# A change to a kernel

A Trainium2 kernel in raw Bass. Each change is traced through the code before it is run; then its result is given, and at the end why.

## The inputs

From the reference program:

~~~python
D_MODEL = 1024
BATCH = 1
SEQ = 512
DEPTH = 1
DEC_BATCH = 8
DEC_SEQ = 8
PAST_LEN = 4096
PAGE_SIZE = 128
EPS = 1e-6
D_FF = ((8 * D_MODEL // 3 + 127) // 128) * 128
GLA_WIDTH = D_MODEL // 2
GLA_HEADS = 4
GLA_DV = GLA_WIDTH // GLA_HEADS
GLA_DK = GLA_DV // 2
GLA_QK_WIDTH = GLA_HEADS * GLA_DK
GLA_GATE_RANK = 16
GLA_TAU = 16.0
GLA_CHUNK = 16
S5_WIDTH = D_MODEL - GLA_WIDTH
S5_P = 16
S5_GROUPS = S5_WIDTH // S5_P
S5_N = 64
S5_DT_MIN = 0.001
S5_DT_MAX = 0.1
MIX_WIDTH = GLA_WIDTH + S5_WIDTH
CROSS_HEADS = 4
CROSS_DH = D_MODEL // CROSS_HEADS
MEM_LEN = 256
IN_SIZES = (GLA_QK_WIDTH, GLA_QK_WIDTH, GLA_WIDTH, GLA_GATE_RANK, GLA_WIDTH, S5_WIDTH)
IN_WIDTH = sum(IN_SIZES)
SPLIT_POINTS = tuple(int(s) for s in np.cumsum(IN_SIZES)[:-1])
kernel_name = "hymba_gla_s5_macaron_decode_step"
~~~

The reference program's inputs, by name, type and shape:

~~~text
x_prompt: float32 [1, 512, 1024]
x_sample: float32 [8, 8, 1024]
state_gla: float32 [1, 8, 4, 64, 128]
state_s5_re: float32 [1, 8, 32, 64]
state_s5_im: float32 [1, 8, 32, 64]
cache_mem_k: float32 [1, 8, 256, 4, 256]
cache_mem_v: float32 [1, 8, 256, 4, 256]
mem_prompt: float32 [1, 256, 1024]
g_ffn1: float32 [1, 1024]
w_ffn1_gu: float32 [1, 1024, 5632]
w_ffn1_down: float32 [1, 2816, 1024]
g_mix: float32 [1, 1024]
w_in: float32 [1, 1024, 2064]
w_gla_gate: float32 [1, 16, 256]
b_gla_gate: float32 [1, 256]
g_gla_out: float32 [1, 128]
s5_lambda_re: float32 [1, 32, 64]
s5_lambda_im: float32 [1, 32, 64]
s5_log_dt: float32 [1, 32]
s5_b_re: float32 [1, 32, 64, 16]
s5_b_im: float32 [1, 32, 64, 16]
s5_c_re: float32 [1, 32, 16, 64]
s5_c_im: float32 [1, 32, 16, 64]
s5_d: float32 [1, 32, 16]
s5_w_glu: float32 [1, 32, 16, 16]
s5_b_glu: float32 [1, 32, 16]
w_out: float32 [1, 1024, 1024]
g_cross: float32 [1, 1024]
g_mem: float32 [1, 1024]
w_cq: float32 [1, 1024, 1024]
w_ckv: float32 [1, 1024, 2048]
w_co: float32 [1, 1024, 1024]
g_ffn2: float32 [1, 1024]
w_ffn2_gu: float32 [1, 1024, 5632]
w_ffn2_down: float32 [1, 2816, 1024]
g_final: float32 [1024]
~~~

## The kernel

This version passes the check below. Parts that the changes do not touch are left out, as marked.

~~~python
import math
from contextlib import ExitStack
import concourse.bass as bass
from concourse import mybir
F32 = mybir.dt.float32
F32R = mybir.dt.float32r
I32 = mybir.dt.int32
ALU = mybir.AluOpType
ACT = mybir.ActivationFunctionType
AX = mybir.AxisListType.X
P = 128
D = 1024
KD = D // P
TP, NB, BT = 512, 8, 8
TS = NB * BT
T = TP + TS
TH = T // 2
NT = (T + P - 1) // P
F = 2816
FT = F // P
FGROUPS = (8, 8, 6)
# ... lines 22 to 27 left out
G, N5, P5 = 32, 64, 16
L5 = 8
# ... lines 30 to 38 left out
MW = 10752
# ... lines 40 to 42 left out
def hymba_kernel(nc, A, O, consts):
    with ExitStack() as ctx:
# ... lines 45 to 50 left out
        def S(name):
            if name not in sems:
                sems[name] = ctx.enter_context(nc.semaphore(name))
            return sems[name]
# ... lines 55 to 65 left out
        xh = sb("xh", [P, KD, T], F32R)
        xl = sb("xl", [P, KD, T], F32R)
# ... lines 68 to 74 left out
        sq = sb("sq", [P, 2, T])
# ... lines 76 to 80 left out
        AR = sb("AR", [P, 16 * T + MW])
        PR = AR[:, 0:16 * T].rearrange("p (f t) -> p f t", t=T)
        MM = AR[:, 16 * T:16 * T + MW]
        def view(base, at, *dims):
            n = 1
            for d in dims:
                n *= d
            v = base[:, at:at + n]
            if len(dims) == 1:
                return v
            names = "abcd"[:len(dims)]
            return v.rearrange(f"p ({' '.join(names)}) -> p {' '.join(names)}",
                               **{k: d for k, d in zip(names[1:], dims[1:])})
        PS = ctx.enter_context(nc.psum_tensor("PS", [P, 8, 512], F32))
        def bank(b, *dims, at=0, rows=P):
            n = 1
            for d in dims:
                n *= d
            v = PS[0:rows, :, :].rearrange("p b n -> p (b n)")[:, b * 512 + at:b * 512 + at + n]
            if len(dims) == 1:
                return v
            names = "abcd"[:len(dims)]
            return v.rearrange(f"p ({' '.join(names)}) -> p {' '.join(names)}",
                               **{k: d for k, d in zip(names[1:], dims[1:])})
        zb = gua[:, 1:3, :]
        QP = view(Hs, 0, 2, T)
        KS = PR[:, 6:8, :]
        TOT = {1: zb, 2: gs.rearrange("p (f n) -> p f n", f=2), 4: view(MM, 10384, 2, T // 4), 8: view(MM, 8896, 2, T // 8),
# ... lines 109 to 128 left out
        CA = view(MM, 0, G, L5 + 1, P5)
        tc = view(MM, 4608, G, C5P)
        sg = view(MM, 6656, G, C5P)
        sm = view(cst, C_SCAN, 15, G)
        x0 = view(MM, 9776, NB, G)
        s1 = view(MM, 10032, NB, G)
# ... lines 135 to 137 left out
        bU, bV, BV, Bb = (view(AR, 512 * i, G, P5) for i in range(4))
        cU, cV = (view(AR, 2048 + 512 * i, G, P5) for i in range(2))
        pr, pi = (view(AR, 3072 + 288 * i, G, L5 + 1) for i in range(2))
        prr, pir = (view(AR, 3648 + 256 * i, G, L5) for i in range(2))
        x0s = view(AR, 4160, NB, G)
        dd = AR[0:P5, 4416:4416 + G]
        prep = AR[:, 4448:5120]
        WT = view(AR, 5120, G, L5, P5)
# ... lines 146 to 173 left out
        PT = view(AR, 8 * T, H, 2, TP)
        KB = [view(Hs, 2048 * i, 2, D) for i in range(4)]
        KB += [view(Xs, 4096, 2, D), view(Xs, 6144, 2, D), KB[0], KB[1]]
        VB = [KB[2], KB[3], KB[4], KB[5], view(MM, 0, 2, D), view(MM, 2048, 2, D), view(AR, 2048, 2, D), KB[4]]
        KBT = [[view(Hs, 8192, 2, M), view(Hs, 8704, 2, M), view(AR, 8704, 2, M), view(MM, 10240, 2, M)],
               [view(Xs, 2048 + 512 * i, 2, M) for i in range(4)]]
        pp = view(Xs, 0, H, M)
        att = view(Xs, 1024, 16)
        os = view(Xs, 1040, 2, M)
        attd = view(Xs, 1552, 16)
        ppd = view(Xs, 8192, 2, M)
        qz = view(MM, 8192, KD, NB, 4 * BT)
        PTz = view(AR, 0, 2, H, NB, 4 * BT)
# ... lines 187 to 193 stand in the diff
        kept = [view(acc, 0, 2, TH), view(cst, C_SCAN + 15 * G, 2, TH)]
        sum3 = view(MM, 10240, HK, P)
        sums124 = bank(4, 3, HK * P)
        e1, e2, e4, e5 = (sq[:, i // 2, i % 2 * TH:i % 2 * TH + TH] for i in range(4))
        A11, A12, S1, S2, S4, A22, S3 = range(7)
        def operand(v, j, low):
            if j >= A22:
                return (xl if low else xh)[:, 0:HK, TH + P * (j - A22):TH + P * (j - A22 + 1)]
            return view(ARr, 16 * T + 1024 * (5 * (v % 2) + j) + 512 * low, HK, P)
# ... lines 203 to 212 left out
        groups = []
# ... lines 214 to 241 left out
        FIRST_UNIT = [0]
# ... lines 243 to 249 left out
        def after(v):
# ... lines 251 to 268 left out
        x_hi, x_lo = S("x_hi"), S("x_lo")
        acc_zero = S("acc_zero")
        ss, rt, r_ready = S("ss"), S("rt"), S("r_ready")
        g_scaled, g_act, hid, hid_hi, hid_lo = (S(n) for n in (
            "g_scaled", "g_act", "hid", "hid_hi", "hid_lo"))
        gla_out, s5_out, kv_out = S("gla_out"), S("s5_out"), S("kv_out")
# ... lines 275 to 281 stand in the diff
            return 3 * r if r <= 4 else 12 + 2 * (r - 4)
        block = ctx.enter_context(nc.Block())
        class Mark:
            def __init__(self, eng):
                self.eng, self.n = eng, {}
            def __call__(self, ins, name, by=1):
                ins.then_inc(S(name), by)
# ... lines 289 to 293 left out
        def _(e):
# ... lines 295 to 297 left out
            def parameters(i):
                with nc.allow_non_contiguous_dma(reason="16-column rows of w_in, small parameters"):
                    if i == 1:
# ... lines 301 to 303 left out
                        e.dma_start(sm[:, 0, :], A["s5_log_dt"].broadcast_to([P, G])).then_inc(S("d_s5"), 16)
# ... lines 305 to 356 left out
            for n in range(4, groups[W_O]["n0"] + 4):
# ... lines 358 to 371 left out
                if 0 <= s0 < L5:
                    e.wait_ge(S("tt_zero"), 1)
                    e.wait_ge(S("dve_points"), POINT["ktd_ok"])
                    for s in (s0, s0 + 1):
                        e.dma_start(TT[P5 * s:P5 * s + P5, :, P5 * s:P], Kt[:, :, 0:P - P5 * s]).then_inc(S("tt_in"), 16)
                if n == groups[KV]["n0"] + 5:
# ... lines 378 to 380 left out
                    e.wait_ge(S("dve_points"), POINT["s1o_ok"])
# ... lines 382 to 411 left out
        def _(e):
# ... lines 413 to 417 left out
            def sums(m):
# ... lines 419 to 423 left out
                for k in range(KD - 1 if m == 4 else KD):
# ... lines 425 to 427 left out
                    e.tensor_tensor(acc[:, 0:T], acc[:, 0:T], sq[:, k % 2, :], ALU.add).then_inc(acc_ready, 1)
            mark = Mark(e)
            TTT, TSC = e.tensor_tensor, e.tensor_scalar
            def own(ins):
                mark(ins, "pool_own")
            def point(ins, value):
                ins.then_inc(S("pool_points"), 1)
                e.wait_ge(S("pool_points"), value)
            def mul(o, a, b):
                own(TTT(o, a, b, ALU.mult))
# ... lines 438 to 453 left out
            def times(o_r, o_i, a_r, a_i, b_r, b_i, u, v):
                mul(u, a_r, b_r)
                mul(v, a_i, b_i)
                own(TTT(o_r, u, v, ALU.subtract))
                mul(u, a_r, b_i)
                mul(v, a_i, b_r)
                own(TTT(o_i, u, v, ALU.add))
            def one_col(t, j):
                return t[:, :, j:j + 1].rearrange("p g a -> p (g a)")
            def wide(t, n):
                return t[:, :, None].broadcast_to([P, G, n])
            def s5_chain():
                dt, dr, th, mag, r8, sn, cs, lr, li, t0, t1, t2, fr, fi = (sm[:, i, :] for i in range(14))
                e.wait_ge(S("prep_in"), 4)
# ... lines 468 to 491 left out
            def s5_parameters():
                dt, dr, th, mag, r8, sn, cs, lr, li, t0, t1, t2, fr, fi = (sm[:, i, :] for i in range(14))
# ... lines 494 to 507 left out
                for w in (1, 2, 4):
                    times(pr[:, :, w + 1:2 * w + 1], pi[:, :, w + 1:2 * w + 1], pr[:, :, 1:w + 1], pi[:, :, 1:w + 1],
                          pr[:, :, w:w + 1].broadcast_to([P, G, w]), pi[:, :, w:w + 1].broadcast_to([P, G, w]),
                          view(prep, 0, G, w), view(prep, 256, G, w))
                for d, src in ((prr, pr), (pir, pi)):
                    own(e.tensor_copy(d, src[:, :, 0:L5][:, :, ::-1]))
                e.wait_ge(S("d_s5"), 16 * 12)
                own(TSC(bV[0:64], bV[0:64], -1.0, None, ALU.mult))
                tb = view(prep, 0, G, P5)
                mul(Bb, bU, wide(fr, P5))
                mul(tb, bV, wide(fi, P5))
                own(TTT(Bb, Bb, tb, ALU.add))
# ... lines 520 to 540 stand in the diff
                    times(t0, t1, cs, sn, cs, sn, t2, dr)
                    mul(t2, t0, t0)
                    mul(dr, t1, t1)
                    own(TTT(t2, t2, dr, ALU.add))
# ... lines 545 to 568 stand in the diff
                    e.wait_ge(S("hi_ok"), 4 * v + 1)
                    TTT(operands(v, A11, 2, 1), raw[:, n % 4, :].rearrange("p (s x) -> p s x", s=2),
                        operands(v, A11, 2, 0).bitcast(F32), ALU.subtract).then_inc(S("lo_a"), 1)
                    e.wait_ge(S("hi_ok"), 4 * v + 4)
                    TTT(operand(v, A22, 1), raw[:, (n + 1) % 4, 512:1024].rearrange("p (k n) -> p k n", k=HK),
                        operand(v, A22, 0).bitcast(F32), ALU.subtract).then_inc(S("lo_a"), 1)
            plain_lows(0)
            s5_chain()
            plain_lows(1)
            e.wait_ge(S("pr_done"), 7 * FIRST_FFN2)
# ... lines 579 to 587 stand in the diff
            point(TSC(PR[:, 4:6, :], PR[:, 4:6, :], DK ** -0.5, None, ALU.mult), POINT["q_ok"])
            e.wait_ge(S("cst_in"), 48)
            e.wait_ge(S("u2_ok"), 3)
            e.wait_ge(S("u2_a"), 2)
            point(TTT(keep5, sm[:, 4, :][:, :, None].broadcast_to([P, G, C5P]),
                chunk_keep[:, None, :].broadcast_to([P, G, C5P]), ALU.mult), POINT["keep_ok"])
            e.wait_ge(S("d_ok"), 5)
            e.memset(wglu, 0.0).then_inc(S("tt_zero"), 1)
            e.wait_ge(S("dve_points"), POINT["scan_ok"])
            mark(e.memset(XS[:, :, 0:1], 0.0), "xs_ends")
            mark(e.tensor_copy(XS[:, :, C5P:C5], x0.rearrange("p b g -> p g b")), "xs_ends")
# ... lines 599 to 601 left out
            e.wait_ge(S("pe_points"), POINT["s1_mm"])
# ... lines 603 to 607 left out
            for c in range(4):
                e.tensor_copy(qz[:, :, c::4, BT * c:BT * c + BT],
                              qT[:, :, TP:T].rearrange("p f (b t) -> p f b t", b=NB)[:, :, c::4, :]).then_inc(S("qz_ok"), 1)
            e.wait_ge(S("qz_ok"), 4)
            e.wait_ge(S("s_mm"), 4)
            e.memset(PTz, 0.0).then_inc(S("pool_points"), 1)
# ... lines 614 to 618 left out
        def _(e):
# ... lines 620 to 622 left out
            def dense(n, par, K, xa, xb, width=TH, parts=2, ready=None, inside=None, each=None, ahead=False):
                e.wait_ge(w_lo, seq(n) + 3)
                if not ahead:
                    e.wait_ge(ps_free, seq(n) + 1)
                b0 = 6 if ahead else 2 * par
                last = None
                for i in range(K):
                    k = i
                    if ready:
                        e.wait_ge(ready[0], ready[1] + i + 1)
                    for wi, (w, x) in enumerate(((wh, xa), (wh, xb), (wl, xa))):
                        for j in range(parts):
                            last = mm(bank(b0 + j, width), w[:, par, k * P:(k + 1) * P],
                                      x[:, k, j * width:(j + 1) * width],
                                      start=(i == 0 and wi == 0), stop=(i == K - 1 and wi == 2))
                    if inside and i == inside[1]:
                        inside[0]()
                    if each:
                        each(i)
                last.then_inc(mm_done, 1)
# ... lines 643 to 692 left out
            def s5_turn():
                e.wait_ge(S("d_s5"), 16 * 12)
                for j in range(4):
                    last = e.transpose(bank(5, P, at=j * P), nat[:, j, :], ident)
                last.then_inc(S("pe_points"), 1)
                e.wait_ge(S("x0n_in"), 64)
                for j in range(2):
                    e.transpose(bank(6, P, at=j * P), x0n[:, j, :], ident)
# ... lines 701 to 708 stand in the diff
                    for j in range(4):
                        last = e.transpose(bank(4 + r % 2, P, at=j * P), WT[:, 4 * r + j, :, :].rearrange("p s q -> p (s q)"), ident)
                    last.then_inc(S("win_mm"), 1)
                    if r == 1:
                        for i in range(8):
                            for q in range(4):
                                g = 8 * q + i
                                last = mm(PS[32 * q:32 * q + P5, 6 + i // 4, (i % 4) * P:(i % 4 + 1) * P], Bb[:, g, :],
                                          CA[:, g, 0:L5, :].rearrange("p j q -> p (j q)"), skip_group_check=True)
                        last.then_inc(S("pe_points"), 1)
            def product(v, j, b, x_h, x_l, begins=True):
                for k in range(HK):
# ... lines 721 to 724 left out
            def unit(v):
                n, first, U = units[v], v in FIRST_UNIT, u_bank(v)
# ... lines 727 to 729 left out
                if v == 0:
                    e.wait_ge(S("prep_in"), 4)
# ... lines 732 to 741 left out
                e.wait_ge(S("t1_lo"), base + HK)
                product(v, S1, 2, tok_h[:, :, 0, :], tok_l[:, :, 0, :])
                product(v, A12, 1, xh[:, hi, lo_t], xl[:, hi, lo_t])
                e.wait_ge(S("t_lo"), base + HK)
# ... lines 746 to 754 left out
            def seven_group(i, within=None, each=None):
# ... lines 756 to 758 left out
                for b in range(KD):
# ... lines 760 to 763 left out
                    dense(groups[gi]["n0"] + b, b % 2, groups[gi]["K"], yh, yl, ready=(hid_lo, groups[gi - 1]["f0"]) if b == 0 else None,
                          each=each if b == KD - 1 else None)
                    if within and b == 3:
                        within()
            dense(0, 0, KD, xh, xl, ready=(x_lo, 0), each=turn_next)
            e.wait_ge(x_ev[0], 4)
            e.wait_ge(x_ev[1], 4)
            dense(1, 1, KD, xh, xl)
# ... lines 772 to 779 stand in the diff
            dense_group(4, xh, xl)
            dense_group(5, yh, yl, ready=(hid_lo, groups[4]["f0"]))
            s5_matrices()
            def gate_rank(k0):
                if k0 == 0:
                    e.wait_ge(S("dve_points"), POINT["wzg_ok"])
# ... lines 786 to 794 left out
            def turn_u(s):
                if s == 0:
                    e.wait_ge(ps_free, seq(groups[W_IN]["n0"]) + 6)
                    e.wait_ge(S("dve_points"), POINT["zg_ok"])
# ... lines 799 to 803 left out
            def turn_u2(r):
                if r == 0:
                    e.wait_ge(S("ut_ok"), L5 // 2)
                    e.wait_ge(S("ut_v"), L5 // 2)
# ... lines 808 to 830 left out
            def s5_outputs(r):
                if r == 0:
                    e.wait_ge(S("tt_in"), 16 * L5)
# ... lines 834 to 846 left out
            def turn_z(s):
                if s == 0:
                    e.wait_ge(S("dve_points"), POINT["s1_ok"])
# ... lines 850 to 858 left out
            def turn_v(j):
                if j == 0:
                    e.wait_ge(ps_free, seq(groups[W_IN + 1]["n0"]) + 6)
                    e.wait_ge(S("dve_points"), POINT["s1o_ok"])
# ... lines 863 to 872 left out
            def glu(f):
                if f == 0:
                    e.wait_ge(S("zt_ok"), L5 // 2)
                    e.wait_ge(S("zt_a"), L5 // 2)
# ... lines 877 to 924 left out
            def level(r):
                if r == 0:
                    e.wait_ge(S("pool_points"), POINT["q_ok"])
# ... lines 928 to 930 left out
                else:
                    e.wait_ge(S("dve_points"), POINT["qp_ok"])
# ... lines 933 to 990 left out
            def decode_outputs():
# ... lines 992 to 996 left out
                e.wait_ge(S("dve_points"), POINT["qm_ok"])
# ... lines 998 to 1249 left out
        def _(e):
            mark = Mark(e)
            def conv(n):
                if n >= len(blocks) or n in sevens:
                    return
                K = blocks[n][0]["K"]
                e.wait_ge(raw_in[n % 4], 16 * (n // 4 + 1))
                e.wait_ge(mm_done, seq(n) + 1)
                e.activation(wh[:, n % 2, 0:K * P], raw[:, n % 4, 0:K * P], ACT.Copy).then_inc(w_hi, 1)
            def group(gi, body, hook=None):
                g = groups[gi]
                for i in range(g["n"]):
                    n = g["n0"] + i
                    if hook and i == 0 and gi:
                        hook()
                    if n != 1:
                        conv(n + 2)
                    if n == 0:
                        hook()
                        conv(3)
                    body(i // 2, n, i % 2)
            def norm_in(m, i, par):
# ... lines 1272 to 1274 left out
                if m == 1 and k == 0:
                    e.wait_ge(S("prep_in"), 10)
# ... lines 1277 to 1279 left out
                e.activation(sq[:, par, :], chunk(h, k), ACT.Square).then_inc(sq_ready, 1)
# ... lines 1281 to 1287 left out
            def high_gate(v):
                e.wait_ge(raw_in[units[v] % 4], 16 * (units[v] // 4 + 1))
                if v >= 2:
                    e.wait_ge(S("pr_done"), 7 * v - 11)
                e.activation(operands(v, A11, 2, 0), raw[:, units[v] % 4, :].rearrange("p (s x) -> p s x", s=2),
                             ACT.Copy).then_inc(S("hi_ok"), 1)
            def high_sums(v):
                e.wait_ge(S("sum_ok"), 4 * v + 4)
                if v >= 2:
                    e.wait_ge(S("pr_done"), 7 * v - 9)
                e.activation(operands(v, S1, 3, 0), sums124, ACT.Copy).then_inc(S("hi_ok"), 1)
            def high_last(v):
# ... lines 1300 to 1305 left out
                e.activation(operand(v, S3, 0), sum3, ACT.Copy).then_inc(S("hi_ok"), 1)
# ... lines 1307 to 1311 left out
            def tokens_high(k, base=0):
                kk = k % HK
                if k < HK:
                    e.wait_ge(S("t_sum"), base + kk + 1)
                    e.activation(tok_h[:, kk, 0, :], tok_f[:, kk, 0, :], ACT.Copy).then_inc(S("t_hi"), 1)
                else:
                    e.wait_ge(S("t_sum"), base + HK + 3 * kk + 3)
                    e.activation(tok_h[:, kk, 1:4, :], tok_f[:, kk, 1:4, :], ACT.Copy).then_inc(S("t_hi"), 1)
# ... lines 1320 to 1342 left out
            def hidden(i, n, par, g):
                if par == 0:
                    e.wait_ge(g_scaled, i + (g["f0"] + 1))
                    e.activation(act[:], gs[:], ACT.Silu).then_inc(g_act, 1)
                else:
                    e.wait_ge(hid, i + (g["f0"] + 1))
                    e.activation(chunk(yh, i), us[:], ACT.Copy).then_inc(hid_hi, 1)
            def second_half_high():
                e.wait_ge(S("kept_ok"), 2)
                for i in range(2):
                    e.activation(xh[:, 2 * i:2 * i + 2, TH:T], kept[i], ACT.Copy).then_inc(S("kept_ok"), 1)
            def seven_group(i):
                for v in range(FIRST_UNIT[i], FIRST_UNIT[i + 1]):
                    unit(v)
                hidden_high(v)
                g = groups[groups.index(seven_groups[i]) + 1]
                for b in range(KD):
# ... lines 1360 to 1367 stand in the diff
                        if b == KD - 1:
                            mark(e.activation(mst[:, 5:6], eps[:], ACT.Sqrt), "act_own")
                        e.wait_ge(ps_free, seq(n) + 3)
                        norm_in(4, b // 2, b % 2)
            def row_squares(j):
                w = min(P, T - j * P)
# ... lines 1374 to 1388 left out
            e.wait_ge(S("prep_in"), 1)
            for k in range(KD):
                xt = bank(2 + 2 * (k % 3), T)
                e.wait_ge(S("x_tr"), k + 1)
                e.activation(xh[:, k, :], xt, ACT.Copy, scale=gains[:, G_FFN1, k:k + 1]).then_inc(x_hi, 1)
# ... lines 1394 to 1408 left out
            for k in range(HK):
                gained(k, G_FFN1)
            e.wait_ge(S("xg_ok"), HK)
            for i in range(2):
                e.activation(kept[i], xg[:, 2 * i:2 * i + 2, TH:T], ACT.Copy).then_inc(S("kept_ok"), 1)
            hidden(0, 0, 0, groups[0])
            for k in range(HK):
                tokens_high(k)
            hidden(0, 1, 1, groups[0])
            conv(4)
            tokens_high(4)
            hidden(1, 2, 0, groups[0])
# ... lines 1421 to 1432 stand in the diff
            seven_group(1)
            group(4, lambda i, n, par: hidden(i, n, par, groups[4]))
            def norm1(i, n, par):
                e.wait_ge(ps_free, seq(n) + 3)
                norm_in(1, i, par)
            group(5, norm1)
# ... lines 1439 to 1449 left out
            def swap(half):
                gg = slice(16 * half, 16 * half + 16)
                e.wait_ge(S("dve_points"), POINT["scan_ok"])
                e.activation(zin[0:64, gg, :], zz[64:128, gg, :], ACT.Copy).then_inc(S("swap_a"), 1)
            def gelu(r):
                e.wait_ge(S("y_mm"), r + 1)
                for t in range(2):
                    e.activation(Y2[:, 4 * t:4 * t + 4, 64 * r:64 * r + 64].rearrange("p t (g q) -> p g t q", g=4),
                                 bank(4 + r % 4, 4, L5, P5, rows=C5)[:, :, 4 * t:4 * t + 4, :], ACT.Gelu_apprx_tanh).then_inc(S("y_g"), 1)
            def beside(b):
                if b == 4:
                    e.wait_ge(S("tt_in"), 16 * L5)
                    for s in range(0, L5, 2):
                        e.wait_ge(S("ut_mm"), s + 1)
                        e.activation(UT[:, :, s, :], bank(4 + s % 4, G, P5, rows=C5), ACT.Copy).then_inc(S("ut_ok"), 1)
# ... lines 1465 to 1482 left out
                elif b == 9:
                    e.wait_ge(S("pe_points"), POINT["z_mm"])
# ... lines 1485 to 1490 left out
                elif b in (10, 11):
                    e.wait_ge(S("dve_points"), POINT["s1_ok"])
                    for r in range(4 * b - 40, 4 * b - 36):
                        gelu(r)
                elif b == 12:
                    e.wait_ge(S("y_mm"), 8)
                    e.dma_start(mnat, A["mem_prompt"][0].rearrange("(j p) d -> p j d", p=P)).then_inc(S("mem_in"), 16)
                    for s, tiles, part in ((0, (), ()), (2, (0, 1), ()), (4, (2, 3), (0,)), (6, (4,), (1,))):
                        e.wait_ge(S("zt_mm"), s + 1)
                        e.activation(zT[:, :, s::L5], bank(4, 4, C5), ACT.Copy).then_inc(S("zt_a"), 1)
# ... lines 1501 to 1508 left out
                elif b == 13:
# ... lines 1510 to 1512 left out
                    e.wait_ge(S("dve_points"), POINT["sp_ok"])
# ... lines 1514 to 1522 left out
                elif b == 14:
                    for q in range(KD):
                        e.wait_ge(S("memt_mm"), q + 1)
                        e.activation(mh[:, q, :], bank(4 + q % 4, M), ACT.Copy, scale=gains[:, G_MEM, q:q + 1]).then_inc(S("memx_hi"), 1)
                        if q == 3:
                            e.wait_ge(S("mix_ok"), 4)
                            e.activation(zb, zt, ACT.Exp, scale=1.0 / TAU).then_inc(S("a_ok"), 1)
# ... lines 1530 to 1539 left out
            def gated(i):
# ... lines 1541 to 1557 left out
                elif i == 12:
                    e.wait_ge(S("dve_points"), POINT["oms_ok"])
# ... lines 1560 to 1580 left out
            def norm2(i, n, par):
# ... lines 1582 to 1584 left out
                if k == 4:
                    e.wait_ge(S("snew_ok"), 2 * NB)
# ... lines 1587 to 1671 left out
            e.wait_ge(S("t_lo"), 2 * HK)
# ... lines 1673 to 1691 left out
        def _(e):
            mark = Mark(e)
            TTT, TSC, STT, CP = e.tensor_tensor, e.tensor_scalar, e.scalar_tensor_tensor, e.tensor_copy
            def own(ins):
                mark(ins, "dve_own")
            def point(ins, value):
                ins.then_inc(S("dve_points"), 1)
                e.wait_ge(S("dve_points"), value)
            def conv(n):
                if n >= len(blocks) or n in sevens:
                    return
                K = blocks[n][0]["K"]
                e.wait_ge(w_hi, seq(n) + 1)
                TTT(wl[:, n % 2, 0:K * P], raw[:, n % 4, 0:K * P], wh[:, n % 2, 0:K * P].bitcast(F32), ALU.subtract).then_inc(w_lo, 1)
            def group(gi, body, hook=None, after=None):
                g = groups[gi]
                for i in range(g["n"]):
                    n = g["n0"] + i
                    if hook and i == 0:
                        if not gi:
                            conv(2)
                        hook()
                        if gi:
                            conv(n + 2)
                    e.wait_ge(mm_done, seq(n) + 3)
                    body(i // 2, n, i % 2)
                    if n == 0:
                        conv(3)
                    elif not (hook and i == 0) and n != 1:
                        conv(n + 2)
                    if after:
                        after(i // 2, n, i % 2)
# ... lines 1724 to 1727 left out
            def norm_in(m, i, par):
                k = i * 2 + par
                if m < 4:
                    e.wait_ge(x_hi, i * 2 + (8 * m + par + 1))
                    STT(chunk(xl, k), chunk(h, k), gains[:, gain_of[m], bass.ds(k, 1)], chunk(xh, k).bitcast(F32),
                        ALU.mult, ALU.subtract).then_inc(x_lo, 1)
# ... lines 1734 to 1740 left out
            def rms(m):
                if m == 0:
# ... lines 1743 to 1746 left out
                    for j in range(NT):
                        w = min(P, T - j * P)
                        TSC(xdiag[0:w, j * P:j * P + w], ident[0:w, 0:w], roots[0:w, j:j + 1], float(D), ALU.mult, ALU.mult).then_inc(S("xdiag_ok"), 1)
# ... lines 1750 to 1754 left out
            def down(g):
                def body(i, n, par):
                    k = i * 2 + par
                    hk = chunk(h, k)
                    STT(two(hk), halves(2 * par), 0.5 if g["half"] else 1.0, two(hk), ALU.mult, ALU.add).then_inc(ps_free, 1)
                return body
            def normed(g):
                def after(i, n, par):
                    e.wait_ge(ps_free, seq(n) + 3)
                    norm_in(g["norm"], i, par)
                return after if g["norm"] is not None else None
            def down_group(gi, hook=None):
                group(gi, down(groups[gi]), hook=hook, after=normed(groups[gi]))
            def raw_half(n, a):
                return raw[:, n % 4, 512 * a:512 * a + 512]
            def sum_of(j, v):
                g, u = units[v], units[v] + 1
                if j == S1:
                    e.wait_ge(raw_in[g % 4], 16 * (g // 4 + 1))
                    e.wait_ge(raw_in[u % 4], 16 * (u // 4 + 1))
                    if v:
                        e.wait_ge(S("lo_s"), 2 * v - 1)
                    ins = TTT(bank(4, 512), raw_half(u, 0), raw_half(u, 1), ALU.add)
                elif j == S2:
                    e.wait_ge(S("sum_ok"), 4 * v + 1)
                    ins = TTT(bank(5, 512), bank(4, 512), raw_half(g, 0), ALU.add)
                elif j == S3:
                    if v:
                        e.wait_ge(S("lo_s"), 2 * v)
                    ins = TTT(view(MM, 10240, 512), raw_half(g, 0), raw_half(u, 0), ALU.add)
                else:
                    e.wait_ge(S("sum_ok"), 4 * v + 2)
                    ins = TTT(bank(6, 512), bank(5, 512), raw_half(g, 1), ALU.add)
                ins.then_inc(S("sum_ok"), 1)
            def low_sums(v):
                e.wait_ge(S("hi_ok"), 4 * v + 2)
                TTT(operands(v, S1, 3, 1), sums124, operands(v, S1, 3, 0).bitcast(F32), ALU.subtract).then_inc(S("lo_s"), 1)
            def low_last(v):
                e.wait_ge(S("hi_ok"), 4 * v + 3)
                TTT(operand(v, S3, 1), sum3, operand(v, S3, 0).bitcast(F32), ALU.subtract).then_inc(S("lo_s"), 1)
            def tokens_low(k, base=0):
                kk = k % HK
                e.wait_ge(S("t_hi"), base + k + 1)
                if k < HK:
                    TTT(tok_l[:, kk, 0, :], tok_f[:, kk, 0, :], tok_hf[:, kk, 0, :], ALU.subtract).then_inc(S("t1_lo"), 1)
                else:
                    TTT(tok_l[:, kk, 1:4, :], tok_f[:, kk, 1:4, :], tok_hf[:, kk, 1:4, :], ALU.subtract).then_inc(S("t_lo"), 1)
            def token_sums(k, which=G_FFN1):
# ... lines 1803 to 1805 left out
                if k < HK:
                    e.wait_ge(S("xg_ok"), k + (1 if which == G_FFN1 else HK + 1))
                    TTT(tok_f[:, k, 0, :], xg[:, k, 0:TH], xg[:, k, TH:T], ALU.subtract).then_inc(S("t_sum"), 1)
# ... lines 1809 to 1813 left out
            def finish(v):
                e.wait_ge(S("pr_done"), 7 * v + 7)
                e.wait_ge(S("e_ok"), 4 * v + 4)
                TTT(two(us[:]), two(sq[:, 1, :]), bank(u_bank(v), TH)[:, None, :].broadcast_to([P, 2, TH]), ALU.subtract).then_inc(S("c_ok"), 1)
# ... lines 1818 to 1821 left out
            def hidden_low(v):
# ... lines 1823 to 1825 left out
                TTT(yl[:, f, :], us[:], yh[:, f, :].bitcast(F32), ALU.subtract).then_inc(hid_lo, 1)
            def unit(v):
# ... lines 1828 to 1844 left out
                TTT(two(gs[:]), two(sq[:, 0, :]), halves(1), ALU.add).then_inc(S("c_ok"), 1)
                e.wait_ge(S("c_ok"), 2 * v + 1)
                TTT(gs[:], gs[:], R[:], ALU.mult).then_inc(g_scaled, 1)
            def hidden(i, n, par, g):
                if par == 0:
                    TTT(two(gs[:]), halves(6 if n == 2 else 0), two(R[:]), ALU.mult).then_inc(g_scaled, 1)
                    e.wait_ge(g_scaled, i + (g["f0"] + 1))
                    e.sem_inc(ps_free, 1)
                else:
                    TTT(two(us[:]), halves(2), two(R[:]), ALU.mult).then_inc(ps_free, 1)
                    e.wait_ge(ps_free, seq(n) + 3)
                    e.wait_ge(g_act, i + (g["f0"] + 1))
                    TTT(us[:], us[:], act[:], ALU.mult).then_inc(hid, 1)
            def second_half_low():
                e.wait_ge(S("kept_ok"), 4)
                for i in range(2):
                    TTT(xl[:, 2 * i:2 * i + 2, TH:T], kept[i], xh[:, 2 * i:2 * i + 2, TH:T].bitcast(F32), ALU.subtract).then_inc(S("kept_ok"), 1)
            def plain_low(i, n, par, g):
                if par:
                    e.wait_ge(hid, i + (g["f0"] + 1))
                    e.wait_ge(hid_hi, i + (g["f0"] + 1))
                    TTT(chunk(yl, i), us[:], chunk(yh, i).bitcast(F32), ALU.subtract).then_inc(hid_lo, 1)
            def seven_group(i, within=None):
# ... lines 1868 to 1872 left out
                for b in range(KD):
                    n = g["n0"] + b
                    e.wait_ge(mm_done, seq(n) + 3)
                    STT(two(h[:, b, :]), halves(2 * (b % 2)), 0.5, two(h[:, b, :]), ALU.mult, ALU.add).then_inc(ps_free, 1)
                    if n == len(blocks) - 1:
                        e.wait_ge(ps_free, seq(n) + 3)
# ... lines 1879 to 1889 stand in the diff
                        within()
            def parameters_turned():
                e.wait_ge(S("lam_mm"), 2)
                mark(CP(sm[:, 7:9, :], bank(4, 2, G)), "prep_in")
                own(TTT(sm[:, 12:14, :], sm[:, 7:9, :], sm[:, 7:9, :], ALU.mult))
# ... lines 1895 to 1900 stand in the diff
                mark(CP(cU[0:64], cc[0:64]), "prep_in")
                mark(TSC(cU[64:128], cc[64:128], -1.0, None, ALU.mult), "prep_in")
                mark(TSC(cV[0:64], cc[64:128], -1.0, None, ALU.mult), "prep_in")
                mark(TSC(cV[64:128], cc[0:64], -1.0, None, ALU.mult), "prep_in")
                e.wait_ge(S("pe_points"), POINT["x0_mm"])
                mark(CP(x0, bank(6, NB, G)), "prep_in")
                mark(CP(x0s, bank(6, NB, G, at=256)), "prep_in")
            e.sem_inc(w_lo, 2)
            e.sem_inc(mm_done, 2)
            e.sem_inc(ps_free, 2)
            e.wait_ge(S("lam_mm"), 1)
            mark(CP(gains[:, G_FFN1, :], bank(1, KD)), "prep_in")
            for k in range(KD):
# ... lines 1914 to 1917 left out
                STT(xl[:, k, :], h[:, k, :] if k % 2 == 0 else xt, gains[:, G_FFN1, k:k + 1], xh[:, k, :].bitcast(F32),
                    ALU.mult, ALU.subtract).then_inc(x_lo, 1)
                if k % 2:
                    CP(h[:, k, :], xt).then_inc(x_ev[1], 1)
                if k == 0:
                    conv(0)
                if k == 6:
# ... lines 1925 to 1931 stand in the diff
                    conv(n + 3 if n == 0 else n + 2)
                if n == 0:
                    for k in range(HK):
                        token_sums(k)
# ... lines 1936 to 1957 stand in the diff
            e.wait_ge(S("pe_points"), POINT["kt_mm"])
            e.wait_ge(S("win_a"), 4)
            for q in range(4):
                mark(CP(Kt[:, 8 * q:8 * q + 8, :], PS[32 * q:32 * q + P5, 6:8, :].rearrange("p b (i j) -> p (b i) j", j=P)), "s5_v")
            own(TTT(ktmp, ident[0:P5, None, 0:P5].broadcast_to([P5, G, P5]), dd[:, :, None].broadcast_to([P5, G, P5]), ALU.mult))
            point(TTT(Kt[:, :, 0:P5], Kt[:, :, 0:P5], ktmp, ALU.add), POINT["ktd_ok"])
            e.wait_ge(S("wzg_in"), 16)
            point(TTT(wzg, wzg, gains[:, G_MIX, :][:, :, None].broadcast_to([P, KD, RANK]), ALU.mult), POINT["wzg_ok"])
            def proj(f0, scales):
                def body(i, n, par):
                    f = i * 2 + (f0 + par)
                    TTT(two(chunk(PR, f)), halves(2 * par), two(R[:]), ALU.mult).then_inc(ps_free, 1)
# ... lines 1970 to 1972 left out
            def rotate(r):
                n = min(G, 7 * r + 7) - 7 * r
                gg = slice(7 * r, 7 * r + n)
# ... lines 1976 to 1982 left out
            def rotate_back(half):
                gg = slice(16 * half, 16 * half + 16)
# ... lines 1985 to 1994 left out
            def beside(b):
                if b == 3:
                    e.wait_ge(S("cst_in"), 48)
                    e.wait_ge(S("pe_points"), POINT["zg_mm"])
                    point(TTT(two(zg), PS[:, 6:8, 0:TH], two(R[:]), ALU.mult), POINT["zg_ok"])
                elif b == 4:
                    e.wait_ge(S("tt_in"), 16 * L5)
                    for s in range(1, L5, 2):
                        e.wait_ge(S("ut_mm"), s + 1)
                        CP(UT[:, :, s, :], bank(4 + s % 4, G, P5, rows=C5)).then_inc(S("ut_v"), 1)
# ... lines 2005 to 2009 left out
                elif b == 6:
                    e.wait_ge(S("pool_points"), POINT["tables_ok"])
# ... lines 2012 to 2016 left out
                elif b == 8:
                    rotate(4)
                    fl = "p g c -> p (g c)"
                    e.wait_ge(S("pool_points"), POINT["keep_ok"])
# ... lines 2021 to 2023 left out
                elif b == 10:
                    rotate_back(1)
                    own(TTT(sm[:, 14, :], one_col(zz, C5P - 1), one_col(zin, C5P - 1), ALU.subtract))
                    e.sem_inc(S("dve_points"), 1)
# ... lines 2028 to 2030 left out
                elif b == 12:
                    e.wait_ge(S("pe_points"), POINT["s1_mm"])
# ... lines 2033 to 2052 left out
                elif b == 14:
                    for k in range(KD):
                        e.wait_ge(S("memx_hi"), k + 1)
                        STT(ml[:, k, :], bank(4 + k % 4, M), gains[:, G_MEM, k:k + 1], mh[:, k, :].bitcast(F32),
                            ALU.mult, ALU.subtract).then_inc(S("memx_lo"), 1)
                        if k == 3:
                            e.wait_ge(S("a_ok"), 1)
                            e.wait_ge(S("pool_points"), POINT["q_ok"])
                            TTT(QP, q, zb, ALU.mult).then_inc(S("dve_points"), 1)
# ... lines 2062 to 2064 left out
            def advance(r):
# ... lines 2066 to 2070 left out
                TTT(to_q, to_q, TOT[hs][:, :, 0:2 * n:2][:, :, :, None].broadcast_to([P, 2, n, hs]), ALU.mult).then_inc(S("lev_g"), 1)
                TTT(to_k, to_k, TOT[hs][:, :, 1:2 * n:2][:, :, :, None].broadcast_to([P, 2, n, hs]), ALU.mult).then_inc(S("lev_g"), 1)
# ... lines 2073 to 2096 left out
            def chunk_states(f):
                e.wait_ge(S("kv_mm"), f + 1)
                for c in range(NCH):
                    part = PS[:, (1 + 2 * (c % 2), 6 + c % 2)[f], (c // 2) * DV:(c // 2 + 1) * DV]
                    if c == 0:
                        ins = CP(Sall[:, f, 1, :], part)
                    else:
                        e.wait_ge(S("st_ok"), NCH * f + c)
                        ins = STT(Sall[:, f, c + 1, :], Sall[:, f, c, :], TOT[64][:, f, c:c + 1], part, ALU.mult, ALU.add)
                    ins.then_inc(S("st_ok"), 1)
# ... lines 2107 to 2121 left out
            def split_mix(m):
                hd = (0, 2, 1, 3)[m]
                e.wait_ge(S("mix_hi"), 5 + m)
                TTT(yl[:, hd, :], og[:, hd, :], yh[:, hd, :].bitcast(F32), ALU.subtract).then_inc(S("mix_ok"), 1)
# ... lines 2126 to 2168 left out
            def sample_states(k):
                e.wait_ge(S("pe_points"), POINT["kvs_mm"])
# ... lines 2171 to 2186 left out
            def proj(f0):
                def body(i, n, par):
                    f = i * 2 + (f0 + par)
                    TTT(two(chunk(PR, f)), halves(2 * par), two(R[:]), ALU.mult).then_inc(ps_free, 1)
# ... lines 2191 to 2202 left out
            def prompt_probs(r):
# ... lines 2204 to 2207 left out
                e.sem_inc(S("p_ok"), 1)
# ... lines 2209 to 2219 left out
            def decode_turned(c):
                e.wait_ge(S("pt_mm"), TURNS["decode"][c])
                e.wait_ge(S("pool_points"), POINT["ptz_zero"])
                for q in range(4):
                    own(CP(PTz[:, :, :, 4 * c + q, BT * q:BT * q + BT], bank(2, 2, H, 4, BT)[:, :, :, q, :]))
                e.sem_inc(S("pt_ok"), 1)
# ... lines 2226 to 2356 left out
~~~

## The check

Each version is built for the chip and then run in the instruction-level simulator with its race detector on. The run must end, and the outputs must be finite and agree with the reference within bounds. A version can fail by a data race, a semaphore race, a deadlock, NaN or inf, wrong values, a read of memory that it has not written, or a refusal by the build. The simulator fills memory that was never written with NaN and refuses most reads of bytes that still belong to an earlier tile. The race detector takes semaphore waits and drains, with what follows from them, as order. Queue order serves between TensorE's matmuls and transposes, except in the row-tile case below; on another engine it does not order a compute instruction's write after an earlier compute instruction's read, whatever the distance. It also counts as data races, when nothing orders them, two engines on one PSUM bank and 32-partition quadrant, reads included; two matmuls from different row tiles of one tiling mode into one bank and quadrant; and two Pool instructions in which different Q7 cores both read or both write the same 16 partitions, the cores being counted from each operand's start partition. A wait on an engine's compute instruction covers its earlier compute instructions. Most reads of SBUF or PSUM bytes last written under another tensor's name are refused, padding included.

## Change 1, to the kernel above

~~~diff
--- before.py
+++ after.py
@@ -187,7 +187,7 @@
         ROWS = dict(prompt=(1, 2, 4, 5), decode=(3, 6))
         EXPS = dict(prompt=(4, 8, 13, 17), decode=(9, 18))
         TURNS = dict(prompt=(1, 2, 3, 5), decode=(4, 6))
-        HK, PLAIN = KD // 2, {(1, 0): 3, (2, 0): 2, (1, 2): FGROUPS[2]}
+        HK, PLAIN = KD // 2, {(1, 0): 4, (2, 0): 2, (1, 2): FGROUPS[2]}
         xg = view(MM, 7168, HK, T)
         tok_h, tok_l = view(ARr, 0, HK, 4, TH), view(ARr, 8 * T, HK, 4, TH)
         tok_hf, tok_f = tok_h.bitcast(F32), view(AR, 8 * T, HK, 4, TH)
@@ -275,7 +275,7 @@
         y_out = S("y_out")
         POINT = {name: i + 1 for names in (
             ("c_mm", "x0_mm", "kt_mm", "zg_mm", "z_mm", "s1_mm", "kvs_mm"),
-            ("wt_ok", "ca_ok", "tables_ok", "q_ok", "keep_ok", "ptz_zero"),
+            ("bb_ok", "tables_ok", "q_ok", "keep_ok", "ptz_zero"),
             ("ktd_ok", "wzg_ok", "zg_ok", "scan_ok", "s1_ok", "sp_ok", "s1o_ok", "qp_ok", "qm_ok", "oms_ok"))
             for i, name in enumerate(names)}
         def level_count(r):
@@ -520,21 +520,8 @@
                 mul(BV, bV, wide(fr, P5))
                 mul(tb, bU, wide(fi, P5))
                 own(TTT(BV, BV, tb, ALU.subtract))
-                for out, U, V, p_r, p_i, n in ((WT, Bb, BV, prr, pir, L5), (CA, cU, cV, pr, pi, L5 + 1)):
-                    if out is CA:
-                        e.wait_ge(S("prep_in"), 10)
-                    for g in range(0, G, 4):
-                        gg = slice(g, g + 4)
-                        tv = view(AR, 0, 4, n, P5)
-                        def over_j(t):
-                            return t[:, gg, None, :].broadcast_to([P, 4, n, P5])
-                        def over_q(t):
-                            return t[:, gg, :][:, :, :, None].broadcast_to([P, 4, n, P5])
-                        mul(out[:, gg], over_j(U), over_q(p_r))
-                        mul(tv, over_j(V), over_q(p_i))
-                        own(TTT(out[:, gg], out[:, gg], tv, ALU.add))
-                    e.sem_inc(S("pool_points"), 1)
-            def s5_tables(widths, tmp_u, tmp_v):
+                e.sem_inc(S("pool_points"), 1)
+            def s5_tables():
                 dt, dr, th, mag, r8, sn, cs, lr, li, t0, t1, t2, fr, fi = (sm[:, i, :] for i in range(14))
                 a8r, a8i = one_col(pr, 8), one_col(pi, 8)
                 def double():
@@ -545,24 +532,24 @@
                     own(TSC(t2, t2, -0.5, 1.5, ALU.mult, ALU.add))
                     mul(cs, t0, t2)
                     mul(sn, t1, t2)
-                if widths[0] == 1:
-                    t8 = view(prep, 0, NB, G)
-                    mul(s1, x0, a8r[:, None, :].broadcast_to([P, NB, G]))
-                    mul(t8, x0s, a8i[:, None, :].broadcast_to([P, NB, G]))
-                    own(TTT(s1[0:64], s1[0:64], t8[0:64], ALU.subtract))
-                    own(TTT(s1[64:128], s1[64:128], t8[64:128], ALU.add))
-                    for _ in range(3):
-                        double()
-                    own(e.memset(tc[:, :, 0:1], 1.0))
-                    own(e.memset(sg[:, :, 0:1], 0.0))
-                for w in widths:
-                    times(tc[:, :, w:2 * w], sg[:, :, w:2 * w], tc[:, :, 0:w], sg[:, :, 0:w], wide(cs, w), wide(sn, w),
-                          view(tmp_u, 0, G, w), view(tmp_v, 0, G, w))
+                t8 = view(prep, 0, NB, G)
+                mul(s1, x0, a8r[:, None, :].broadcast_to([P, NB, G]))
+                mul(t8, x0s, a8i[:, None, :].broadcast_to([P, NB, G]))
+                own(TTT(s1[0:64], s1[0:64], t8[0:64], ALU.subtract))
+                own(TTT(s1[64:128], s1[64:128], t8[64:128], ALU.add))
+                for _ in range(3):
+                    double()
+                own(e.memset(tc[:, :, 0:1], 1.0))
+                own(e.memset(sg[:, :, 0:1], 0.0))
+                for w in (1, 2, 4, 8, 16, 32):
+                    ng = min(G, 512 // w)
+                    for gg in (slice(g, g + ng) for g in range(0, G, ng)):
+                        times(tc[:, gg, w:2 * w], sg[:, gg, w:2 * w], tc[:, gg, 0:w], sg[:, gg, 0:w], wide(cs, w)[:, gg], wide(sn, w)[:, gg],
+                              view(AR, 0, ng, w), view(AR, 512, ng, w))
                     if w < 32:
                         double()
-                if widths[-1] == 32:
-                    own(TSC(sg[64:128], sg[64:128], -1.0, None, ALU.mult))
-                    e.sem_inc(S("pool_points"), 1)
+                own(TSC(sg[64:128], sg[64:128], -1.0, None, ALU.mult))
+                e.sem_inc(S("pool_points"), 1)
             def plain_lows(i):
                 for v in range(FIRST_UNIT[i], FIRST_UNIT[i + 1]):
                     n = units[v]
@@ -579,9 +566,8 @@
             e.memset(wgate, 0.0).then_inc(s_const, 1)
             s5_parameters()
             e.wait_ge(S("kept_ok"), 6)
+            s5_tables()
             sums(1)
-            e.wait_ge(hid_lo, FT)
-            s5_tables((1, 2, 4, 8, 16, 32), sq.rearrange("p i t -> p (i t)"), zb.rearrange("p i t -> p (i t)"))
             e.wait_ge(mm_done, seq(groups[W_IN]["n0"]) + 2)
             e.memset(TT, 0.0).then_inc(S("tt_zero"), 1)
             e.wait_ge(ps_free, seq(groups[W_IN]["n0"]) + 8)
@@ -701,8 +687,7 @@
                     last = e.transpose(bank(6, P, at=256 + j * P), x0sn[:, j, :], ident)
                 last.then_inc(S("pe_points"), 1)
             def s5_matrices():
-                e.wait_ge(S("pool_points"), POINT["wt_ok"])
-                e.wait_ge(S("pool_points"), POINT["ca_ok"])
+                e.wait_ge(S("s5_mat"), 24)
                 for r in range(8):
                     if r >= 2:
                         e.wait_ge(S(("win_a", "s5_v")[r % 2]), r // 2)
@@ -772,8 +757,8 @@
             dense(2, 0, KD, xh, xl, inside=(spread_roots, 0), ahead=True)
             dense(3, 1, KD, xh, xl)
             parameters_turn()
-            dense(4, 0, KD, xh, xl)
-            dense(5, 1, KD, xh, xl)
+            for n in range(4, 8):
+                dense(n, n % 2, KD, xh, xl)
             seven_group(0)
             seven_group(1, within=s5_turn)
             e.wait_ge(S("kept_ok"), 6)
@@ -1360,8 +1345,11 @@
                     n = g["n0"] + b
                     if b < KD - 2 or i in (1, 4):
                         conv(n + 2)
-                    else:
-                        (high_gate, high_sums)[b - KD + 2](v + 1)
+                    if i in (0, 2, 3):
+                        if b == KD - 3:
+                            high_gate(v + 1)
+                        elif b == KD - 2:
+                            high_sums(v + 1)
                     if i == 1 and b == 2:
                         second_half_high()
                     if i == 4:
@@ -1421,12 +1409,16 @@
             conv(5)
             tokens_high(5)
             hidden(1, 3, 1, groups[0])
+            conv(6)
             tokens_high(6)
+            hidden(2, 4, 0, groups[0])
+            conv(7)
+            tokens_high(7)
+            hidden(2, 5, 1, groups[0])
             high_gate(0)
-            hidden(2, 4, 0, groups[0])
-            tokens_high(7)
+            hidden(3, 6, 0, groups[0])
             high_sums(0)
-            hidden(2, 5, 1, groups[0])
+            hidden(3, 7, 1, groups[0])
             e.wait_ge(S("t_lo"), HK)
             e.wait_ge(S("lam_mm"), 2)
             seven_group(0)
@@ -1879,11 +1871,12 @@
                         TSC(yy[:, b, :], h[:, b, :], gains[:, G_FINAL, b:b + 1], None, ALU.mult).then_inc(S("yy_v"), 1)
                     if b < KD - 2 or i in (1, 4):
                         conv(n + 2)
-                    elif b == KD - 2:
-                        for j in (S1, S2, S3, S4):
-                            sum_of(j, v + 1)
-                    else:
-                        low_sums(v + 1)
+                    if i in (0, 2, 3):
+                        if b == KD - 3:
+                            for j in (S1, S2, S3, S4):
+                                sum_of(j, v + 1)
+                        elif b == KD - 2:
+                            low_sums(v + 1)
                     if i == 1 and b == 2:
                         second_half_low()
                     if within and b == 4:
@@ -1895,6 +1888,33 @@
                 own(TTT(sm[:, 14, :], sm[:, 12, :], sm[:, 13, :], ALU.add))
                 mark(e.reciprocal(sm[:, 14, :], sm[:, 14, :]), "prep_in")
                 mark(CP(gains[:, 1:, :].rearrange("p i k -> p (i k)"), bank(7, 5 * KD, at=KD)), "prep_in")
+            def matrix_step(o):
+                out, U, V, p_r, p_i, n = ((WT, Bb, BV, prr, pir, L5), (CA, cU, cV, pr, pi, L5 + 1))[o // 12]
+                gg = slice(8 * (o // 3 % 4), 8 * (o // 3 % 4) + 8)
+                tv = bank(4, 8, n, P5)
+                def over_j(t):
+                    return t[:, gg, None, :].broadcast_to([P, 8, n, P5])
+                def over_q(t):
+                    return t[:, gg, :][:, :, :, None].broadcast_to([P, 8, n, P5])
+                if o == 0:
+                    e.wait_ge(S("pool_points"), POINT["bb_ok"])
+                e.wait_ge(S("s5_mat"), o)
+                if o % 3 == 0:
+                    ins = TTT(out[:, gg], over_j(U), over_q(p_r), ALU.mult)
+                elif o % 3 == 1:
+                    ins = TTT(tv, over_j(V), over_q(p_i), ALU.mult)
+                else:
+                    ins = TTT(out[:, gg], out[:, gg], tv, ALU.add)
+                ins.then_inc(S("s5_mat"), 1)
+            def third_group(i, n, par):
+                plain_low(i, n, par, groups[4])
+                matrix_step(3 * i + par)
+                if par:
+                    matrix_step(3 * i + 2)
+            def third_down(i, n, par):
+                normed(groups[5])(i, n, par)
+                if 2 * i + par < 6:
+                    matrix_step(18 + 2 * i + par)
             def s5_turned():
                 e.wait_ge(S("pe_points"), POINT["c_mm"])
                 cc = bank(5, G, P5)
@@ -1925,7 +1945,7 @@
                     conv(1)
             conv(2)
             rms(0)
-            for n in range(6):
+            for n in range(8):
                 e.wait_ge(mm_done, seq(n) + 3)
                 hidden(n // 2, n, n % 2, groups[0])
                 if n != 1:
@@ -1936,22 +1956,22 @@
                 elif n == 1:
                     for k in range(HK):
                         tokens_low(k)
-                else:
+                elif n < 6:
                     tokens_low(n + 2)
-                if n == 5:
+                elif n == 7:
                     low_sums(0)
                 plain_low(n // 2, n, n % 2, groups[0])
                 if 0 < n < 5:
                     token_sums(n + 3)
                 if n == 3:
                     parameters_turned()
-                elif n == 4:
+                elif n == 6:
                     for j in (S1, S2, S3, S4):
                         sum_of(j, 0)
             seven_group(0)
             seven_group(1, within=s5_turned)
-            group(4, lambda i, n, par: hidden(i, n, par, groups[4]), after=lambda i, n, par: plain_low(i, n, par, groups[4]))
-            down_group(5)
+            group(4, lambda i, n, par: hidden(i, n, par, groups[4]), after=third_group)
+            group(5, down(groups[5]), after=third_down)
             for r in range(1, 8, 2):
                 e.wait_ge(S("win_mm"), r + 1)
                 mark(CP(Win[:, 4 * r:4 * r + 4, :], bank(5, 4, P)), "s5_v")
~~~

### Trace

1. The diff, in order.
   - `PLAIN[(1, 0)]` goes from 3 to 4: one more plain pair of w blocks in group 0, one unit fewer in seven-group 0.
   - `POINT` for Pool: `wt_ok`, `ca_ok` become `bb_ok`.
   - `s5_parameters`: the Pool loop over `WT` and `CA` goes, with `e.wait_ge(S("prep_in"), 10)`. One `sem_inc` replaces two.
   - `s5_tables`: one call, widths in a loop, temporaries in AR 0..1024 instead of `sq` and `zb`.
   - Pool main: `s5_tables()` moves before `sums(1)`; `e.wait_ge(hid_lo, FT)` goes.
   - PE `s5_matrices`: waits `s5_mat` 24. PE opening: blocks 4 to 7 dense.
   - ACT: gates and sums moved one block earlier at group ends; two more convs and hiddens at the start.
   - DVE: same shift; new `matrix_step` with `tv` in PSUM banks 4 to 6, hooked into groups 4 and 5; opening loop of 8.

2. Group 0 with four pairs. DVE runs n = 0..7; `tokens_low(n + 2)` for n = 2..5 gives k = 4..7, as before. At n = 6 `sum_of` raises `sum_ok` to 4; at n = 7 `low_sums(0)` waits `hi_ok` 2. Can this cycle with ACT? ACT runs `high_gate(0)`, `hidden(3, 6, 0)`, `high_sums(0)`, `hidden(3, 7, 1)`. `hidden(3, 6, 0)` waits for `g_scaled` from DVE's n = 6 body, which precedes the sums; `high_sums(0)` then gets `sum_ok` 4 and gives `hi_ok` 2 before ACT waits on `hid` of n = 7. DVE posts that `hid` before `low_sums(0)`. No cycle in these lines. PE's `range(4, 8)` supplies `mm_done` for n = 6 and 7.

3. Group ends. At b = 5 DVE runs four `sum_of(j, v + 1)` and at b = 6 `low_sums(v + 1)`; ACT runs `high_gate(v + 1)` at b = 5 and `high_sums(v + 1)` at b = 6. `low_sums` needs `hi_ok` 4(v+1)+2, which ACT gives after `sum_ok` from DVE's b = 5. The guard `i in (0, 2, 3)` skips `i` = 1 and 4, the last seven-group of each FFN, as the old if/else did. The order holds.

4. Point counts. Pool raises `pool_points` once after `BV` (`bb_ok` = 1) and once at the end of the tables (`tables_ok` = 2), then `q_ok` = 3. These match the new tuple.

5. `matrix_step` counting. `third_group` calls 3i+par, then 3i+2 when par is 1: i = 0 gives 0, 1, 2; i = 5 gives 15, 16, 17. `third_down` gives 18..23 for 2i+par < 6. Total 24, the value PE waits for. o = 0..11 is `WT`, 12..23 `CA`; `o // 3 % 4` walks four slices of 8 groups. Each step waits `s5_mat` >= o, so it follows the completion of the step before, and the reuse of `tv` is ordered.

6. Operands. `tv` is 8·8·16 = 1024 floats (banks 4, 5) or 8·9·16 = 1152 (banks 4, 5 and 128 floats of 6), fp32, written by VectorE, which may write PSUM. The add has one PSUM input, `tv`, within the Trainium skill's limit in its PSUM page of one PSUM tensor input per VectorE instruction. Three free dims per operand also fit. `dense` in groups 4 and 5 uses banks 0 to 3 (`2 * par + j`). PE next writes banks 4 to 7 in `s5_matrices` behind the `s5_mat` 24 wait. Where the norm after group 5 puts its sums is in left-out lines.

7. Inputs of `matrix_step`. `Bb`, `BV`, `prr`, `pr` come from Pool; `e.wait_ge(S("pool_points"), POINT["bb_ok"])` follows them. `cU`, `cV` come from DVE's own `mark(..., "prep_in")` in `s5_turned`; whether `Mark` also waits is in left-out lines. `CA` at MM 0..4608 lay under unit operands, and Pool's `pr_done` wait precedes `bb_ok`.

8. Table temporaries. `view(AR, 0, ng, w)` and `view(AR, 512, ng, w)` have ng·w at most 512: floats 0..1024, where `bU` and `bV` lay. `BV` starts at 1024 and `Bb` at 1536, so DVE's live inputs are spared. Could a projection write AR 0..576 (`chunk(PR, 0)`) too early? Its `TTT` multiplies by `R`, and the sums behind that norm pass through Pool's `sums(1)`, now after the tables; the chain from `acc_ready` to `R` itself is left out. Nothing printed contradicts the order.

9. `tc` and `sg` at MM 4608..8704 overlap old operands and `xg` (MM 7168..9472). `pr_done` >= 7·`FIRST_FFN2` covers the units, and `kept_ok` 6 from DVE covers its earlier reads. No conflict with those here.

10. Which waits went with the removed block? `prep_in` 10 was one. The marks on `prep_in`: the FFN1 gains (1), `sm[:, 7:9]` (2), the reciprocal (3), the other gains (4), four `cU`/`cV` copies (8), `x0` (9), `x0s` (10). So that wait covered `x0` and `x0s` as well as `cU` and `cV`. Pool no longer reads `cU` and `cV`, but `s5_tables` still opens with `mul(s1, x0, ...)` and `mul(t8, x0s, ...)`. Pool's other printed `prep_in` wait is 4, in `s5_chain`.

11. Does another wait order that read after the copies? Pool waits `pr_done` >= 7·`FIRST_FFN2`, a PE count reached before the down blocks of seven-group 1; `d_s5` counts DMA loads; then `kept_ok` 6. DVE raises `kept_ok` to 6 in `second_half_low()` at `i == 1 and b == 2`. `s5_turned`, holding `mark(CP(x0, bank(6, NB, G)), "prep_in")`, is the `within` of the same seven-group and runs at b == 4, two blocks later. So `kept_ok` 6 covers DVE only up to b = 2.

12. Could the dropped `hid_lo` wait have been a second guard? The old code waited `hid_lo` >= FT before the tables; FT counts all 22 low parts, the last made in group 4, after `s5_turned`. That guard is removed too. Lines 494 to 507 are left out; a `prep_in` 10 there would have made the old explicit wait redundant, and nothing printed shows one.

13. Consequence. Pool's read of `x0` (MM 9776..10032) and DVE's write of it are on two engines with no semaphore path from the write to the read. The bytes there earlier held unit operands, so a too-early read would give finite stale values; on a favourable schedule the values are right. The race detector objects in either case.

14. Weighing. The rest of the rearrangement closes on the printed lines: steps, points and AR/PSUM placement agree. The certain fault is the unguarded Pool read of `x0` and `x0s`, present on every schedule and met ahead of any output comparison. Wrong values would be the second symptom. The forecast is a data race on SBUF between VectorE's copies of `x0`/`x0s` and Pool's products in `s5_tables`.

Verdict before the run: it fails with a data race (chance of passing: 8 in 100).

### Result

The version read memory that it had not written, or went out of bounds.

~~~text
RuntimeError: Attempt to read data for sbuf tensor AR (id: 27) accessed memory that's potentially conflicting with
  - ARr (line 48, 
~~~

## Trying a fix

Steps 10 and 11 found it. The cut message gives no offset; `AR` is likely Pool's unguarded `x0`, over `operand` bytes last written as `ARr`. `x0s` lies over `tok_h`. The dropped `prep_in` 10 must return where `s5_tables` reads both.

~~~diff
--- before.py
+++ after.py
@@ -533,4 +533,5 @@
                     mul(cs, t0, t2)
                     mul(sn, t1, t2)
+                e.wait_ge(S("prep_in"), 10)
                 t8 = view(prep, 0, NB, G)
                 mul(s1, x0, a8r[:, None, :].broadcast_to([P, NB, G]))
~~~

The tenth `prep_in` follows both copies, so Pool reads bytes written under `AR`. DVE reaches it at b == 4 of seven-group 1, after PE's `s5_turn`; neither needs the tables or `sums(1)` first, so no cycle appears. No count or space changes. The remaining risk is a second fault in the moved work: PSUM banks 4 to 6 under `tv`, or left-out users of AR 0..1024. The printed orders make a pass likely. Chance of passing: 84 in 100.

The patched version passed the check.

The passing run confirms that the restored order ends the refusal and that no fault which the check finds stood behind it in the moved work; the patched version was not run on a chip. The patch cures the fault. The doublings in `s5_tables` do not read `x0`. That no cycle could arise rested partly on left-out lines.

## Why change 1 failed

The check's text decides: most reads of SBUF or PSUM bytes last written under another tensor's name are refused. Before the change, the wait in the `CA` half of Pool's matrix loop protected the table reads too, since `s5_tables` followed it in program order. The wait for `hid_lo` at `FT`, which the change also removed, covered them a second time, as step 12 found. A chip could be harmed: the Trainium skill's architecture page says engines synchronize only through semaphores, so `s1` could be built from leftover operands.

The trace in hindsight. Steps 10 to 12 reached the cause. Step 13 went wrong. It held that "The bytes there earlier held unit operands, so a too-early read would give finite stale values" and that "The race detector objects in either case", without asking under which name those operands were written. `operand` returns a view of `ARr`, while `x0` is a view of `MM`, a slice of `AR`. A read that comes before the copy therefore stops the run with the name refusal.

Step 14 repeated the slip by forecasting a data race, with wrong values as the second symptom. The missing order is a race in substance, but the run reported the name check. The trace named no other fault, and the patched version, which passed, adds this one wait alone.

To carry over. When a change deletes a block together with its wait, list every later read and write that the wait also covered, and check whether another wait still orders each. Where the bytes are shared between two tensor names, ask which name wrote them last before choosing between a race and a refused read.
